# A change to a kernel

A Trainium2 kernel in raw Bass. Each change is traced through the code before it is run; then its result is given, and at the end why.

## The inputs

From the reference program:

~~~python
D_MODEL = 1024
BATCH = 1
SEQ = 512
DEPTH = 1
CTX_LEN = 256
GRID_W = 64
GDN_HEADS = 4
GDN_HEAD_DIM = 128
GDN_WIDTH = GDN_HEADS * GDN_HEAD_DIM
CONV_W = 5
CHUNK = 64
ROPE_BASE = 10000.0
NA_HEADS = 8
NA_HEAD_DIM = 64
NA_WIDTH = NA_HEADS * NA_HEAD_DIM
NA_ROWS = 8
NA_COLS = 16
MIX_WIDTH = GDN_WIDTH + NA_WIDTH
IN_COLS = 4 * GDN_WIDTH + 4 * GDN_HEADS + 3 * NA_WIDTH
N_EXPERTS = 16
CAPACITY_FACTOR = 2
D_EXPERT = 1024
EPS = 1e-6
DEPTH_2 = 2
N_META = 16
D_MIX = D_MODEL
D_POOL = D_MIX // 4
D_CONV = D_MIX // 4
D_RET = D_MIX - D_POOL - D_CONV
POOL_WINDOWS = (2, 4, 8, 16)
N_POOL_GROUPS = len(POOL_WINDOWS)
POOL_GROUP = D_POOL // N_POOL_GROUPS
CONV_WIDTH = 31
RET_HEADS = 4
RET_HEAD_DIM = D_RET // RET_HEADS
D_FF = ((8 * D_MODEL // 3 + 63) // 64) * 64
D_IN = D_POOL + 2 * D_CONV + 4 * D_RET
DEEPNORM_ALPHA = (2.0 * DEPTH_2) ** 0.25
DEEPNORM_BETA = (8.0 * DEPTH_2) ** -0.25
LN_EPS = 1e-5
_drawn_inputs = setup_inputs
def setup_inputs(seed=0):
    out = dict(first_inputs(seed))
    for name, value in second_inputs(seed + 1).items():
        if name != "x":
            out[name + "_2"] = value
    return out
def setup_inputs(seed=0):
    import zlib
    import numpy as np
    out = dict(_drawn_inputs(seed))
    spreads = {}
    factors = {'b_mod': 3.33,
     'norm_ffn': 2.715,
     'a_log': 3.447,
     'gdn_norm': 3.768,
     'na_rpb': 8.0,
     'pool_scale_2': 5.206,
     'conv_db_2': 8.0,
     'conv_ln_g_2': 6.159,
     'conv_ln_b_2': 8.0,
     'ret_gn_g_2': 5.336}
    for name, (base, spread) in spreads.items():
        noise = np.random.default_rng([zlib.crc32(name.encode()), seed]).standard_normal(out[name].shape)
        drawn = base * np.exp(spread * noise) if base else spread * noise
        out[name] = __import__('jax').numpy.asarray(drawn.astype(out[name].dtype))
    for name, factor in factors.items():
        out[name] = (out[name] * factor).astype(out[name].dtype)
    return out
~~~

## The kernel

This version passes the check below. Parts that the changes do not touch are left out, as marked.

~~~python
import numpy as np
import concourse.bass as bass
from concourse import mybir
from contextlib import ExitStack
F32 = mybir.dt.float32
F32R = mybir.dt.float32r
U32 = mybir.dt.uint32
ALU = mybir.AluOpType
ACT = mybir.ActivationFunctionType
AX = mybir.AxisListType
P = 128
D = 1024
DK = D // P
T, TC = 512, 256
TT, TCT, NT = T // P, TC // P, (T + TC) // P
HG, DH = 4, 128
HN, DN = 8, 64
GRID = 64
ROWS = T // GRID
# ... lines 20 to 23 left out
HALFP, NLEV = 64, 6
# ... lines 25 to 32 left out
L = T + NMETA
# ... lines 34 to 43 left out
RH, RD = 4, 128
# ... lines 45 to 53 left out
def table1():
    p = np.arange(P)[:, None]
    f = np.arange(P)[None, :]
    t = {"ident": p == f, "ones": np.ones((P, P)), "le": p <= f, "ge": p >= f, "lt": p < f, "gt": p > f}
    q, h = p % HALFP, f[:, 0:HALFP]
    t["half_ident"] = q == h
    for d in range(2):
        for lev in range(NLEV):
            b = 1 << lev
# ... lines 63 to 68 stand in the diff
    col = (tok % GRID)[:, :, None] * inv
    cos = np.concatenate([np.cos(row), np.cos(row), np.cos(col), np.cos(col)], -1)
    sin = np.concatenate([-np.sin(row), np.sin(row), -np.sin(col), np.sin(col)], -1)
    t["cos"], t["sin"] = cos.reshape(P, -1), sin.reshape(P, -1)
    t["iota"] = np.broadcast_to(np.arange(CAP) + 1, (P, CAP))
    t["fold"] = p % 32 == f[:, 0:16]
    return {k: np.asarray(v, np.float32) for k, v in t.items()}
def table2():
    t = {}
    t["ident"] = np.eye(P)
# ... lines 79 to 105 left out
    out, at = {}, 0
# ... lines 107 to 112 left out
        self.arena, self.at, self.end, self.base = arena, start, end, base
# ... lines 114 to 123 left out
class PhaseSems:
    def __init__(self, nc):
        self.nc, self.stack, self.held = nc, ExitStack(), []
    def __call__(self, name):
        s = self.stack.enter_context(self.nc.semaphore(name))
        self.held.append(s)
        return s
    def clear(self, sp):
        for s in self.held:
# ... lines 133 to 148 left out
        PS = ctx.enter_context(nc.psum_tensor("PS", [P, 8, 512], F32))
# ... lines 150 to 157 left out
        B = E["high_map"] = Map(E["high"], HIGH, TOTAL, HIGH)
# ... lines 159 to 163 left out
def first_block(E):
    nc, A, arena, PS, slots = (E[k] for k in ("nc", "A", "arena", "PS", "slots"))
# ... lines 166 to 168 left out
    B = Map(arena, RING * SLOT, E["TOTAL"])
    tab = B.take(n1)
    B.at = RING * SLOT + HT_AT
    C = {k: tab[:, a:a + n] for k, (a, n) in o1.items()}
# ... lines 173 to 185 left out
    S = Map(arena, RING1 * SLOT, RING * SLOT)
# ... lines 187 to 190 left out
    R = Map(arena, rest_at, E["TOTAL"])
# ... lines 192 to 236 left out
    def mod_biased(dve, j, bank):
        dve.wait_ge(part_ps, j + 1)
        dve.wait_ge(bias_in, 32 * (j // 4 + 1))
        nc.vector.tensor_tensor(part_of(j), PS[:, bank, :], brow[:, j % 4, :], ALU.add).then_inc(part_sb, 1)
# ... lines 241 to 248 left out
    def diagonal(dve, n, a, b):
        dve.wait_ge(sq_done, n + 1)
        nc.vector.tensor_scalar(rstd[:, a:b], ss[:, a:b], 1.0 / D, EPS, ALU.mult, ALU.add).then_inc(sq_sum, 1)
# ... lines 252 to 254 left out
        nc.vector.tensor_tensor(dg[:, a:b, :], over(C["ident"], b - a), spread(rstd[:, a:b], P), ALU.mult).then_inc(dg_sb, 1)
# ... lines 256 to 261 left out
    with nc.Block("modulate") as block:
# ... lines 263 to 281 left out
        def _(act):
            act.dma_start(sel, A["sel"].rearrange("p (a n) -> p a n", a=2)).then_inc(sel_in, 16)
            act.dma_start(C["ident"], A["tab1"][:, 0:P]).then_inc(ident_in, 16)
# ... lines 285 to 366 left out
def attention(E, V):
    nc, A, arena, PS, slots = (E[k] for k in ("nc", "A", "arena", "PS", "slots"))
    sem = V["sem"]
    used, C, hT, yT, sm = E["used"], V["C"], V["hT"], V["yT"], V["sm"]
    chunk_wait, load_chunk = V["chunk_wait"], V["load_chunk"]
    R = Map(arena, V["rest_at"], E["TOTAL"])
# ... lines 373 to 375 left out
    S = Map(arena, RING1 * SLOT, RING * SLOT)
# ... lines 377 to 412 left out
    with nc.Block("na_project") as block:
# ... lines 414 to 428 left out
        def _(pe):
            for g, (kind, m) in enumerate(groups):
# ... lines 431 to 464 left out
                first, second = mod_step(g)
# ... lines 466 to 476 left out
        def evacuate(eng, e, g, done):
# ... lines 478 to 485 left out
            dst = (nqT[:, m, :] if q else nkT[:, m, TC:]).rearrange("p (c r) -> p r c", r=ROWS)
# ... lines 487 to 491 left out
        def _(dve):
# ... lines 493 to 495 left out
            for g in range(len(groups)):
# ... lines 497 to 500 left out
                first, second = mod_step(g)
                if second is not None:
                    dve.wait_ge(mod_ps, second - M0 + 1)
                    row = OUTROW[second // 2][:, (second % 2) * 512:(second % 2 + 1) * 512]
                    if second // 2 == 4:
                        if second == 8:
                            dve.wait_ge(nffn_in, 16)
                        nc.vector.scalar_tensor_tensor(row, PS[:, 7, :], 1.0, nffn[:, (second % 2) * 512:(second % 2 + 1) * 512],
                                                       ALU.add, ALU.mult).then_inc(mod_sb, 1)
                    else:
                        nc.vector.tensor_copy(row, PS[:, 7, :]).then_inc(mod_sb, 1)
                if first is not None:
                    if first >= M0 + 2:
                        dve.wait_ge(mod_ps, first - M0 - 1)
# ... lines 515 to 547 left out
    with nc.Block("na_attend") as block:
        @block.sync
        def _(sp):
            sp.dma_start(nvs[0:64, :, :], nv[64:128, TCT:NT - 1, :]).then_inc(nvs_in, 16)
            sp.dma_start(nvs[64:128, :, :], nv[0:64, TCT + 1:NT, :]).then_inc(nvs_in, 16)
# ... lines 553 to 584 left out
                            last = nc.tensor.transpose(turned(e)[:, t * P:(t + 1) * P], sc[:, j % SCN, e * W + t * P:e * W + (t + 1) * P], C["ident"])
# ... lines 586 to 666 left out
def spread(ap, n):
    return ap.unsqueeze(2).to_broadcast([P, ap.shape[1], n])
def over(ap, h):
    return ap.unsqueeze(1).to_broadcast([ap.shape[0], h, ap.shape[1]])
def heads(ap, h=HG):
    return ap.rearrange("p (h d) -> p h d", h=h)
def delta_rule(E, V):
    nc, A, arena, PS, slots = (E[k] for k in ("nc", "A", "arena", "PS", "slots"))
    sem = PhaseSems(nc)
    used, C, hT, yT, sm = E["used"], V["C"], V["hT"], V["yT"], V["sm"]
    chunk_wait, load_chunk = V["chunk_wait"], V["load_chunk"]
    R = Map(arena, V["rest_at"], E["TOTAL"])
    ktok, qT, kT = R.take(NT, 512), R.take(HG, T), R.take(HG, NT * P)
    sq = R.take(2, 512)
    S = Map(arena, RING1 * SLOT, RING * SLOT)
    vtok, gate = S.take(NT, 512), S.take(TT, 512)
    s_at = S.at
    RAW = 2 + TC + 2 + T + 2
    OUTW = TC + 2 + T
# ... lines 686 to 703 left out
    tiles = {"q": list(range(TCT, NT)), "k": list(range(NT)), "v": list(range(NT))}
    trs = ([("T", "k", t) for t in tiles["k"]] + [("T", "q", t) for t in tiles["q"]] +
           [("B", "k", t) for t in tiles["k"]] + [("T", "v", t) for t in tiles["v"]] +
           [("B", "q", t) for t in tiles["q"]])
    tri = {x: i for i, x in enumerate(trs)}
# ... lines 709 to 711 left out
    def acc_col(t):
        return t * P if t < TCT else 2 + t * P
    EARLY, LATE = Map(arena, s_at, RING * SLOT), Map(arena, V["ht_at"], V["ht_at"] + DK * NT * P)
    X = Map(arena, 0, SLOT)
    B = [{}, {}]
    for k, where in ([(k, EARLY) for k in ("DE", "Lm", "DX", "LT0", "XT")] + [(k, LATE) for k in ("GA", "AT0", "vb", "kbe", "kd", "qv")] +
                     [(k, X) for k in ("AT1", "LT1", "St")]):
        for d in range(2):
            B[d][k] = heads(where.take(512))
    for d in range(2):
        B[d]["GD"] = heads(sq[:, d, :])
    for d in range(2):
        for k, full in (("Xc", "DX"), ("XTc", "DX"), ("Ac", "GA")):
            at = HG * HALFP if k == "XTc" else 0
            B[d][k] = B[d][full].rearrange("p h n -> p (h n)")[:, at:at + HG * HALFP].rearrange("p (h n) -> p h n", h=HG)
    HALVES = (slice(0, HALFP), slice(HALFP, P))
    FAR = [HALVES, HALVES[::-1]]
    PAIRS = (slice(0, 2), slice(2, HG))
    MIXED = (0, 2, 1, 3)
    def held(h, i):
        return HALVES[i if h < 2 else 1 - i]
    def paired(ap):
# ... lines 734 to 739 stand in the diff
    ORDER = [list(range(NT)), [1, 0, 5, 4, 3, 2]]
    INC, STRICT_G, STRICT_L, BACK = ["le", "ge"], ["gt", "lt"], ["gt", "lt"], ["gt", "lt"]
    nq = 24
    eg, ed, gl, nbe = (sm[:, 620 + 48 * i:668 + 48 * i] for i in range(4))
    NS, NLEV_X = NLEV, NLEV - 1
    def quarters(ap):
        return ap[:, 0:HG * HALFP].rearrange("p (h n) -> p h n", h=HG)
    def col(x, d, t):
        return x[:, d * nq + t * HG:d * nq + t * HG + HG]
    def latent(d, s):
        return ORDER[d][s] >= TCT
# ... lines 751 to 754 left out
    (g_sb, k_sb, dm_sb, am_sb, x0_sb, de_sb, ae_sb, lt_sb, vn_sb, o_cp, l_sb, xt0_sb, a_sb, x_sb, xt_sb, at_sb, s_sb, o_add,
     ks_sb, qs_sb, r_sb, sg_sb) = ([sem(f"{x}{d}") for d in range(2)] for x in (
         "g_sb", "k_sb", "dm_sb", "am_sb", "x0_sb", "de_sb", "ae_sb", "lt_sb", "vn_sb", "o_cp", "l_sb", "xt0_sb", "a_sb",
         "x_sb", "xt_sb", "at_sb", "s_sb", "o_add", "ks_sb", "qs_sb", "r_sb", "sg_sb"))
    (d_ps, ad_ps, kk_ps, lt_ps, a_ps, x_ps, xt_ps, ks_ps, qk_ps, qs_ps, vn_ps, o_ps, ds_ps) = ([sem(f"{x}{d}") for d in range(2)] for x in (
        "d_ps", "ad_ps", "kk_ps", "lt_ps", "a_ps", "x_ps", "xt_ps", "ks_ps", "qk_psd", "qs_ps", "vn_ps", "o_psd", "ds_ps"))
# ... lines 761 to 763 left out
    osq = {2: heads(X.take(512)), 1: heads(X.take(512)), 3: B[0]["GA"], 0: B[0]["DX"]}
    def dbank(d, s):
        return 4 * d + 3 if s else (3, 1)[d]
    def spread_decay(pool, s):
        for d in range(2):
            if s >= 2:
                pool.wait_ge(ds_ps[d], s - 1)
            t = ORDER[d][s]
            nc.gpsimd.tensor_tensor(B[d]["GD"], spread(g[:, t, d * HG:d * HG + HG], P), over(C[STRICT_G[d]], HG),
                                    ALU.mult).then_inc(g_sb[d], 1)
    def mask_decay(pool, s):
        for d in range(2):
            t, b = ORDER[d][s], B[d]
            pool.wait_ge(de_sb[d], s + 1)
            nc.gpsimd.tensor_tensor(b["DE"], b["DE"], over(C[STRICT_L[d]], HG), ALU.mult)
            nc.gpsimd.drain()
            nc.gpsimd.tensor_tensor(b["DE"], b["DE"], spread(nb[:, t, d * HG:d * HG + HG], P), ALU.mult)
            nc.gpsimd.drain().then_inc(dm_sb[d], 1)
        for d in range(2):
            b = B[d]
            if latent(d, s):
                pool.wait_ge(ae_sb[d], s - 1)
                nc.gpsimd.tensor_tensor(b[f"AT{s % 2}"], b[f"AT{s % 2}"], over(C[INC[d]], HG), ALU.mult).then_inc(am_sb[d], 1)
    def first_inverse(pool, s):
        for d in range(2):
            b = B[d]
            pool.wait_ge(l_sb[d], s + 1)
            if s:
                pool.wait_ge(a_ps[d], NS * s)
            for r in HALVES:
                nc.gpsimd.drain()
                nc.gpsimd.tensor_tensor(b["Xc"][r, :, :], b["Lm"][r, :, r], over(C[f"lev{d}_0"][r, :], HG), ALU.mult)
            nc.gpsimd.drain()
            nc.gpsimd.tensor_tensor(b["Xc"], b["Xc"], over(C["half_ident"], HG), ALU.add).then_inc(x0_sb[d], 1)
    def state_keys(pe, s):
        for d in range(2):
            t = ORDER[d][s]
            pe.wait_ge(s_sb[d], s)
            if s >= 3:
                pe.wait_ge(o_cp[d], s - 2)
            for h in range(HG):
                last = nc.tensor.matmul(PS[:, 4 * d + 3, h * P:(h + 1) * P], kT[:, h, t * P:(t + 1) * P], B[d]["St"][:, h, :], start=True, stop=True)
# ... lines 806 to 812 left out
    def decay_turned(pe, s):
        for d in range(2):
            if latent(d, s):
                pe.wait_ge(de_sb[d], s + 1)
                for h in range(HG):
                    last = nc.tensor.matmul(PS[:, dbank(d, s), h * P:(h + 1) * P], B[d]["GD"][:, h, :], C[INC[d]], start=True, stop=True)
                last.then_inc(ad_ps[d], 1)
    def key_products(pe, s):
        for d in range(2):
            t = ORDER[d][s]
            if latent(d, s):
                pe.wait_ge(ae_sb[d], s - 1)
            else:
                pe.wait_ge(de_sb[d], s + 1)
            for h in range(HG):
                kh = kT[:, h, t * P:(t + 1) * P]
                last = nc.tensor.matmul(PS[:, dbank(d, s), h * P:(h + 1) * P], kh, kh, start=True, stop=True)
            last.then_inc(kk_ps[d], 1)
    def turn_lower(pe, s):
        for d in range(2):
            pe.wait_ge(l_sb[d], s + 1)
# ... lines 834 to 846 stand in the diff
        for d in range(2):
            if latent(d, s):
                act.wait_ge(ad_ps[d], s - 1)
                nc.scalar.activation(B[d][f"AT{s % 2}"], heads(PS[:, 4 * d + 3, :]), ACT.Exp).then_inc(ae_sb[d], 1)
        turned_lower(act, s)
    def lower(dve, s):
        for d in range(2):
            b = B[d]
            dve.wait_ge(kk_ps[d], s + 1)
# ... lines 856 to 858 left out
            nc.vector.tensor_tensor(b["Lm"], heads(PS[:, dbank(d, s), :]), b["DE"], ALU.mult).then_inc(l_sb[d], 1)
    def first_inverse_turned(dve, s):
        for d in range(2):
            b = B[d]
            dve.wait_ge(lt_sb[d], s + 1)
            for p in PAIRS:
                for i, r in enumerate(HALVES):
                    nc.vector.tensor_tensor(b["XTc"][held(p.start, i), p, :], b[f"LT{s % 2}"][r, p, r], over(C[f"lev{d}_0T"][r, :], 2), ALU.mult)
        nc.vector.drain()
# ... lines 868 to 873 stand in the diff
            for n in range(MODR + 6, W1N):
                load_chunk(sp, n)
            V["sem"].clear(sp)
        @block.gpsimd
        def _(pool):
            nc.gpsimd.memset(raw, 0.0).then_inc(pad_zero, 1)
            for c in "kq":
                for t in tiles[c]:
                    i = nt0[c] + tiles[c].index(t)
# ... lines 883 to 885 left out
                    src = qtok[:, t - TCT, :] if c == "q" else ktok[:, t, :]
# ... lines 887 to 893 left out
        def _(pe):
# ... lines 895 to 915 left out
            def transposes(kind, c):
                if kind == "T":
                    pe.wait_ge(silu_done, CHT * (cidx[c] + 1))
                for t in tiles[c]:
# ... lines 920 to 924 left out
                    for m in range(CHT):
                        if kind == "T":
                            src = acc[:, m, acc_col(t):acc_col(t) + P]
                        else:
                            src = (qtok[:, t - TCT, :] if c == "q" else ktok[:, t, :])[:, m * P:(m + 1) * P]
                        last = nc.tensor.transpose(PS[:, 4 + u % 4, m * P:(m + 1) * P], src, C["ident"])
# ... lines 931 to 945 left out
            transposes("T", "k")
            project(5, 9)
            transposes("T", "q")
# ... lines 949 to 952 left out
            pe.wait_ge(tk_sb, tri["T", "v", 0])
            for d in range(2):
                gd = g[:, :, d * HG:d * HG + HG]
                for i, m in enumerate((INC[d], BACK[d], "ones")):
# ... lines 957 to 969 left out
        def _(act):
# ... lines 971 to 995 left out
            def evac_tr(kind, c):
                for t in tiles[c]:
# ... lines 998 to 1000 left out
                    if kind == "B":
                        dst = qT[:, :, (t - TCT) * P:(t - TCT + 1) * P] if c == "q" else kT[:, :, t * P:(t + 1) * P]
                        nc.scalar.activation(dst, heads(src), ACT.Copy).then_inc(tk_sb, 1)
                    else:
                        dst = qtok[:, t - TCT, :] if c == "q" else (ktok if c == "k" else vtok)[:, t, :]
# ... lines 1006 to 1057 left out
        def _(dve):
            dve.wait_ge(small_in, 16 * 5)
            def conv(c):
                ci = cidx[c]
                lo = 2 + TC if c == "q" else 0
                for m in range(CHT):
# ... lines 1064 to 1066 left out
                    for w in range(CONV):
                        if w:
                            nc.vector.drain()
                        src, dst, k = raw[:, m, lo + w:OUTW + w], acc[:, m, lo:], convw[:, wcol[c] + m, w:w + 1]
# ... lines 1071 to 1075 left out
            def sums(c):
                n = len(tiles[c])
                for t in range(n):
                    i = nt0[c] + t
                    dve.wait_ge(sq_sb, i + 1)
                    nc.vector.reduce_sum(ssn[:, 4 * t:4 * t + 4], heads(sq[:, i % 2, :]), AX.X).then_inc(ss_sb, 1)
                nc.vector.drain()
                nc.vector.tensor_scalar(ssn[:, 0:4 * n], ssn[:, 0:4 * n], EPS, None, ALU.add).then_inc(nrm_ready, 1)
# ... lines 1084 to 1120 left out
            nc.vector.scalar_tensor_tensor(g.rearrange("p t n -> p (t n)"), g.rearrange("p t n -> p (t n)"), 0.0,
                                           t0.rearrange("p t n -> p (t n)"), ALU.max, ALU.add)
# ... lines 1123 to 1125 left out
            nc.vector.tensor_tensor(g, g, alog.unsqueeze(1).to_broadcast([P, NT, 8]), ALU.mult)
# ... lines 1127 to 1130 left out
            for d in range(2):
                nc.vector.tensor_tensor(nbe[:, d * nq:(d + 1) * nq].rearrange("p (t h) -> p t h", t=NT),
                                        eg[:, d * nq:(d + 1) * nq].rearrange("p (t h) -> p t h", t=NT),
                                        nb[:, :, d * HG:d * HG + HG], ALU.mult)
            nc.vector.drain().then_inc(pre_ready, 1)
            lower(dve, 0)
            first_inverse_turned(dve, 0)
# ... lines 1138 to 1141 left out
    with nc.Block("delta") as block:
        @block.gpsimd
        def _(pool):
            def output_added(s):
                for d in range(2):
                    b, o = B[d], heads(o_at[ORDER[d][s] - TCT])
                    pool.wait_ge(o_cp[d], s - 1)
                    pool.wait_ge(qs_sb[d], s - 1)
                    nc.gpsimd.tensor_tensor(o, o, b["kbe"], ALU.add)
                    if s >= 4:
                        nc.gpsimd.drain()
                        nc.gpsimd.tensor_tensor(o, o, b["GD"], ALU.add)
                    nc.gpsimd.drain().then_inc(o_add[d], 1)
            pool.wait_ge(pre_ready, 1)
            for s in range(NT):
# ... lines 1157 to 1160 left out
                for d in range(2):
                    t, b = ORDER[d][s], B[d]
                    if s:
                        pool.wait_ge(ds_ps[d], s)
                    nc.gpsimd.tensor_tensor(b["vb"], heads(vtok[:, t, :]), spread(beta[:, t, d * HG:d * HG + HG], P), ALU.mult)
                    if s + 1 < NT:
                        nc.gpsimd.tensor_tensor(b["kd"], heads(ktok[:, t, :]), spread(col(ed, d, t), P), ALU.mult)
                    nc.gpsimd.drain().then_inc(k_sb[d], 1)
                for d in range(2):
                    b = B[d]
                    if s:
                        pool.wait_ge(ks_sb[d], s)
                        nc.gpsimd.tensor_tensor(b["vb"], b["vb"], b["kbe"], ALU.add)
# ... lines 1174 to 1177 left out
                if 0 < s < NT - 1:
                    for d in range(2):
                        b, t = B[d], ORDER[d][s]
                        if latent(d, s):
                            pool.wait_ge(qs_ps[d], s - 1)
                        else:
                            pool.wait_ge(ks_ps[d], s)
                        nc.gpsimd.tensor_tensor(b["St"], b["St"], spread(col(gl, d, t), P), ALU.mult).then_inc(sg_sb[d], 1)
            for t in range(TT):
                nc.gpsimd.tensor_tensor(heads(gate[:, t, :]), heads(gate[:, t, :]), over(gnw, HG), ALU.mult)
            nc.gpsimd.drain().then_inc(gate_w, 1)
            for t in FORD:
                d = 0 if t >= 2 else 1
                pool.wait_ge(o_add[d], FORD.index(t) // 2 + 3)
                nc.gpsimd.tensor_tensor(osq[t], heads(o_at[t]), heads(o_at[t]), ALU.mult).then_inc(fin_sq, 1)
        @block.tensor
        def _(pe):
            for s in range(NT):
                for lev in range(1, NS + 1):
                    for d in range(2):
                        b, q = B[d], 4 * d
# ... lines 1199 to 1206 stand in the diff
                            pe.wait_ge(x_sb[d], NLEV_X * s + lev - 1)
                        for h in MIXED:
                            if lev < NS:
                                for i, r in enumerate(HALVES):
                                    last = nc.tensor.matmul(head_bank(q + 1, h)[held(h, i), :], b[f"LT{s % 2}"][r, h, r], b["Xc"][r, h, :],
                                                            start=True, stop=True)
                            else:
                                near, far = FAR[d]
                                last = nc.tensor.matmul(PS[far, q + 2, h * HALFP:(h + 1) * HALFP], b[f"LT{s % 2}"][near, h, far], b["Xc"][near, h, :], start=True, stop=True)
                        last.then_inc(a_ps[d], 1)
                    for d in range(2):
                        t, q = ORDER[d][s], 4 * d
                        if lev == NS and latent(d, s):
                            for h in range(HG):
                                last = nc.tensor.matmul(PS[:, q + 1, h * P:(h + 1) * P], kT[:, h, t * P:(t + 1) * P],
# ... lines 1222 to 1231 stand in the diff
                            for h in MIXED:
                                for i, r in enumerate(HALVES):
                                    at = held(h, i)
                                    last = nc.tensor.matmul(head_bank(q + 1, h)[r, :], b["XTc"][at, h, :], b["Ac"][at, h, :], start=True, stop=True)
                            last.then_inc(x_ps[d], 1)
                        for h in range(HG):
                            dst = PS[:, q, h * HALFP:(h + 1) * HALFP]
                            if lev < NS:
                                for r in HALVES:
                                    last = nc.tensor.matmul(dst[r, :], b["Ac"][r, h, :], b["XTc"][r, h, :], start=True, stop=True)
                            else:
# ... lines 1243 to 1248 stand in the diff
                        if lev == 2:
                            decay(pe, s + 1)
                        elif lev == 3:
                            decay_turned(pe, s + 1)
                        elif lev == 4:
                            key_products(pe, s + 1)
# ... lines 1255 to 1267 stand in the diff
                    if s + 1 < NT:
                        pe.wait_ge(lt_sb[d], s + 2)
                    elif s:
                        pe.wait_ge(ks_sb[d], s)
                    for h in range(HG):
# ... lines 1273 to 1278 stand in the diff
                        pe.wait_ge(at_sb[d], s - 1)
# ... lines 1280 to 1286 stand in the diff
                    if latent(d, s):
                        for h in range(HG):
                            last = nc.tensor.matmul(PS[:, obank(d, s), h * P:(h + 1) * P], b[f"AT{s % 2}"][:, h, :], b["qv"][:, h, :],
                                                    start=True, stop=True)
                        last.then_inc(o_ps[d], 1)
            for d in range(2):
                pe.wait_ge(qs_sb[d], NT - 2)
            for t in (2, 3):
                for hf in range(OUTC):
                    chunk_wait(pe, W1N - OUTC + hf)
# ... lines 1297 to 1300 left out
            for t in FORD:
                for h in range(HG):
                    last = nc.tensor.transpose(PS[:, FBANK[t], h * P:(h + 1) * P], o_at[t][:, h * P:(h + 1) * P], C["ident"])
                last.then_inc(fin_ps, 1)
        @block.scalar
        def _(act):
            for s in range(NT):
                for d in range(2 if s else 0):
                    t, b = ORDER[d][s], B[d]
# ... lines 1310 to 1312 left out
                    for h in range(HG):
# ... lines 1314 to 1317 left out
                for d in range(2):
                    act.wait_ge(vn_ps[d], s + 1)
                    nc.scalar.activation(B[d]["qv"], heads(PS[:, 4 * d + 3, :]), ACT.Copy).then_inc(vn_sb[d], 1)
                for d in range(2):
                    t, b, q = ORDER[d][s], B[d], 4 * d
                    if latent(d, s):
                        act.wait_ge(qs_ps[d], s - 1)
                        act.wait_ge(r_sb[d], s + 1)
                        for h in range(HG):
                            nc.scalar.activation(b["kbe"][:, h, :], PS[:, q + 2, h * P:(h + 1) * P], ACT.Copy, scale=col(eg, d, t)[:, h:h + 1])
                        nc.scalar.drain().then_inc(qs_sb[d], 1)
                for d in range(2):
                    if latent(d, s) and s + 1 < NT:
                        act.wait_ge(o_ps[d], s - 1)
                        o = B[d]["GD"] if s >= 4 else heads(o_at[ORDER[d][s] - TCT])
                        nc.scalar.activation(o, heads(PS[:, obank(d, s), :]), ACT.Copy).then_inc(o_cp[d], 1)
# ... lines 1334 to 1336 left out
        def _(dve):
            for s in range(NT):
                for lev in range(1, NS + 1):
                    for d in range(2):
                        b, q = B[d], 4 * d
                        dve.wait_ge(a_ps[d], NS * s + lev)
                        if lev < NS:
                            mask = C[f"lev{d}_{lev}"].unsqueeze(1).unsqueeze(1).to_broadcast([P, 2, 2, HALFP])
                            nc.vector.tensor_tensor(paired(b["Ac"]), two_banks(q + 1), mask, ALU.mult).then_inc(a_sb[d], 1)
# ... lines 1346 to 1348 left out
                    if lev == NS - 1 and s + 1 < NT:
                        lower(dve, s + 1)
                    for d in range(2):
                        if lev == NS and latent(d, s):
# ... lines 1353 to 1355 left out
                            nc.vector.tensor_tensor(at, heads(PS[:, 4 * d + 1, :]), at, ALU.mult).then_inc(at_sb[d], 1)
                    for d in range(2):
                        b, q = B[d], 4 * d
                        if lev < NS:
                            dve.wait_ge(x_ps[d], NLEV_X * s + lev)
                            nc.vector.tensor_tensor(paired(b["Xc"]), paired(b["Xc"]), two_banks(q + 1), ALU.add).then_inc(x_sb[d], 1)
                        dve.wait_ge(xt_ps[d], NS * s + lev)
                        if lev < NS - 1:
                            nc.vector.tensor_tensor(b["XTc"], b["XTc"], quarters(PS[:, q, :]), ALU.add).then_inc(xt_sb[d], 1)
                        elif lev < NS:
                            for p in PAIRS:
                                for i, r in enumerate(HALVES):
                                    at = held(p.start, i)
                                    nc.vector.tensor_tensor(b["XT"][r, p, r], b["XTc"][at, p, :], quarters(PS[at, q, :])[:, p, :], ALU.add)
                            nc.vector.drain().then_inc(xt_sb[d], 1)
                        else:
# ... lines 1372 to 1378 stand in the diff
                        o = heads(o_at[t - TCT])
                        dve.wait_ge(qs_sb[d], s - 1)
                        dve.wait_ge(o_add[1 - d], 1)
                        nc.vector.tensor_tensor(o, o, b["kbe"], ALU.add)
# ... lines 1383 to 1392 stand in the diff
                dve.wait_ge(o_ps[d], NT - 2)
                nc.vector.tensor_tensor(o, o, heads(PS[:, obank(d, NT - 1), :]), ALU.add).then_inc(o_add[d], 1)
            def summed(t):
                dve.wait_ge(fin_sq, FORD.index(t) + 1)
                nc.vector.reduce_sum(ssn[:, 4 * t:4 * t + 4], osq[t], AX.X)
            def gated(t):
                nc.vector.tensor_tensor(heads(o_at[t]), heads(o_at[t]), heads(gate[:, t, :]), ALU.mult)
            summed(2)
            summed(1)
# ... lines 1402 to 1407 left out
            nc.vector.tensor_scalar(ssn[:, 0:16], ssn[:, 0:16], 1.0 / DH, EPS, ALU.mult, ALU.add).then_inc(fin_ss, 1)
# ... lines 1409 to 1413 left out
            for t in FORD:
                nc.vector.tensor_tensor(heads(o_at[t]), heads(o_at[t]), spread(ssn[:, 4 * t:4 * t + 4], P), ALU.mult)
            nc.vector.drain().then_inc(fin_o, 1)
            for n, t in enumerate(FORD):
                dve.wait_ge(fin_ps, n + 1)
                nc.vector.tensor_copy(yT[:, 0:4, t * P:(t + 1) * P], heads(PS[:, FBANK[t], :]))
    E["delta_sems"] = sem
def experts(E, V):
    nc, A, arena, PS, slots = (E[k] for k in ("nc", "A", "arena", "PS", "slots"))
    sem = PhaseSems(nc)
    used, arrived, C, yT, sm = E["used"], E["arrived"], V["C"], V["yT"], V["sm"]
    GT1, A2, SH2, GT2 = V["GT1"], V["A2"], V["SH2"], V["GT2"]
    chunk_wait = V["chunk_wait"]
    R = Map(arena, V["rest_at"], E["TOTAL"])
# ... lines 1428 to 1434 left out
    ye, hs, hid = GT1, A2, SH2
    S = Map(arena, V["ht_at"], V["ht_at"] + DK * NT * P)
    tmp = S.take(2, 512)
    sqs = S.take(D)
    S.at = V["ht_at"] + TT * NE * CAP
    affT, work, code = S.take(T), S.take(T), S.take(T)
# ... lines 1441 to 1447 left out
    x_in2, r_in, y_ps, x1_done, ss_done, rt, rt_sq, h2_done, lt_ps, lgs_sb = (sem(x) for x in (
# ... lines 1449 to 1454 left out
    with nc.Block("route") as block:
# ... lines 1456 to 1469 left out
        def _(pe):
# ... lines 1471 to 1482 left out
                        last = nc.tensor.transpose(PS[:, 4 * half + t, i * P:(i + 1) * P], h2[:, t, k * P:(k + 1) * P], C["ident"])
                    last.then_inc(ht_ps, 1)
            def logits(t):
# ... lines 1486 to 1491 left out
                nc.tensor.drain().then_inc(lt_ps, 1)
# ... lines 1493 to 1515 left out
                last = nc.tensor.transpose(PS[0:NE, 5, t * P:(t + 1) * P], aff[:, t, :], C["ident"])
            last.then_inc(aft_ps, 1)
            for _ in range(15):
                nc.tensor.matmul(PS[:, 7, :], C["ident"], h2T[:, 0, :], start=True, stop=True)
            pe.wait_ge(code_done, 1)
            for t in range(TT):
                last = nc.tensor.transpose(PS[:, 6, t * P:(t + 1) * P], code[:, t * P:(t + 1) * P], C["ident"])
            last.then_inc(ct_ps, 1)
        @block.scalar
        def _(act):
# ... lines 1526 to 1532 left out
            def turned(n):
                t = YORD[n]
                for half in range(2):
                    act.wait_ge(ht_ps, 2 * n + half + 1)
                    nc.scalar.activation(h2T[:, half * 4:half * 4 + 4, t * P:(t + 1) * P], heads(PS[:, 4 * half + t, :]), ACT.Copy).then_inc(ht_sb, 1)
            def logits(n):
                act.wait_ge(lt_ps, n + 1)
# ... lines 1540 to 1556 left out
        def _(dve):
# ... lines 1558 to 1568 left out
            def normed(n):
                t = YORD[n]
                dve.wait_ge(ss_done, n + 1)
                nc.vector.tensor_scalar(rstd[:, n:n + 1], ss[:, n:n + 1], 1.0 / D, EPS, ALU.mult, ALU.add).then_inc(rt, 1)
# ... lines 1573 to 1577 left out
                nc.vector.tensor_tensor(h2[:, t, :], h2[:, t, :], SH2, ALU.add).then_inc(h2_done, 1)
# ... lines 1579 to 1632 left out
    with nc.Block("experts") as block:
# ... lines 1634 to 1699 left out
                    last = nc.tensor.transpose(PS[:, 2, t * P:(t + 1) * P], ow[:, t, :], C["ident"])
# ... lines 1701 to 1706 left out
                        last = nc.tensor.transpose(PS[:, 6 + half, f * P:(f + 1) * P], hid[:, c:c + P], C["ident"])
# ... lines 1708 to 1778 left out
        def _(dve):
# ... lines 1780 to 1790 left out
            def combined(i, cs=range(2 * TT)):
                for c in cs:
# ... lines 1793 to 1795 left out
                    nc.vector.tensor_tensor(x, x, PS[:, c % 2, :], ALU.add).then_inc(cb_sb, 1)
            def pair(i, last=False):
                own_weights(i)
                for j in range(2):
                    (a, b) = OWN[j]
                    for half in range(2):
                        lo, hi = half * 512, (half + 1) * 512
                        dve.wait_ge(hs_sb, 4 * i + (2 * j + half + 1))
                        nc.vector.tensor_tensor(hid[a:b, lo:hi], hs[a:b, lo:hi], PS[a:b, 2 + 2 * j + half, :], ALU.mult).then_inc(hid_sb, 1)
# ... lines 1805 to 1821 left out
            def variance(t):
                dve.wait_ge(sq_done, t + 1)
                nc.vector.tensor_scalar(rstd[:, t:t + 1], ss[:, t:t + 1], 1.0 / D, EPS, ALU.mult, ALU.add).then_inc(va_sb, 1)
            def diagonal(t):
# ... lines 1826 to 1828 left out
                nc.vector.tensor_scalar(diag[:, t, :], C["ident"], rstd[:, t:t + 1], None, ALU.mult).then_inc(dg_sb, 1)
# ... lines 1830 to 1853 left out
CSIZE, PIECES = [], []
# ... lines 1855 to 1880 left out
NS = len(PIECES)
# ... lines 1882 to 1887 left out
def second_block(E):
    nc, A, PS, arrived = (E[k] for k in ("nc", "A", "PS", "arrived"))
# ... lines 1890 to 1894 left out
    B, tab, res, lnin = E["high_map"], E["tab2"], E["res"], E["lnin"]
    C = {k: tab[:, a:a + n] for k, (a, n) in o2.items()}
# ... lines 1897 to 1901 left out
    B.at = -(-B.at // 8) * 8
# ... lines 1903 to 1907 left out
    B.at = -(-B.at // 8) * 8
# ... lines 1909 to 1921 left out
    qT, kT, sg, v = M3.take(RH, L), M3.take(RH, L), M3.take(RH, L), M3.take(5, 512)
# ... lines 1923 to 1929 left out
    def bank(b, h=None):
# ... lines 1931 to 1937 left out
    class Sig:
        def __init__(self, name, per, first=0):
            self.sem, self.per, self.first = sem(name), per, first
        def wait(self, eng, l, n):
            eng.wait_ge(self.sem, n if l is None else l * self.per + (self.first + n))
    class LnSig:
        def __init__(self, name, per, first=None):
# ... lines 1945 to 1978 left out
    def quads(b, at, x, first, last, mean="mean_d"):
# ... lines 1980 to 2025 left out
    def ln_dve(dve, l, uu, evacuate):
# ... lines 2027 to 2031 left out
        def low(k):
            ln_h.wait(dve, l, uu, k + 1)
            nc.vector.scalar_tensor_tensor(h_lo[:, k, :], res[:, k, :], ln_shift(l, uu)[:, k:k + 1], h_hi[:, k, :].bitcast(F32),
                                           ALU.add, ALU.subtract).then_inc(ln_lv.sem, 1)
# ... lines 2036 to 2053 left out
        nc.vector.scalar_tensor_tensor(vq, PS[:, stat_bank(l, uu) + 1, 0:QN], LN_EPS, dsq, ALU.add, ALU.subtract).then_inc(ln_e.sem, 1)
# ... lines 2055 to 2119 left out
        c, at, n = PIECES[j]
# ... lines 2121 to 2137 left out
    def product(b, w, x, first, last, fin=False):
# ... lines 2139 to 2235 left out
    def ffn_dve(dve, l, w):
        fin = final(l, w)
        for g, (f0, nf) in enumerate(GROUPS):
# ... lines 2239 to 2250 left out
            def evacuate(m, apart=4):
# ... lines 2252 to 2254 left out
                nc.vector.scalar_tensor_tensor(toks(res[:, m, :], fin), sums(2 * (m % apart), fin), 0.5, toks(res[:, m, :], fin),
                                               ALU.mult, ALU.add).then_inc(dn_sb.sem, 1)
# ... lines 2257 to 2456 left out
    def mix_act(act, l):
# ... lines 2458 to 2497 left out
        def head_out(h):
            ro_ps.wait(act, l, h + 1)
            nc.scalar.activation(halves(qT[:, h, :]), PS[:, 4:6, 0:LH], ACT.Copy).then_inc(ro_sb.sem, 1)
        def group_square(h):
            gc_sb.wait(act, l, h + 1)
            nc.scalar.activation(sq2[h % 2], qT[:, h, :], ACT.Square).then_inc(gq_sb.sem, 1)
# ... lines 2504 to 2532 left out
    def mix_pool(pool, l):
# ... lines 2534 to 2539 left out
        for i in range(8):
            rope_s.wait(pool, l, i + 1)
            x = (kT if i % 2 else qT)[:, i // 2, :]
            nc.gpsimd.tensor_tensor(x, x, ropet[:, i % 2, :], ALU.add).then_inc(kq_sb.sem, 1)
            if i % 2:
                split_pool(pool, l, S_MIX + 5 + i // 2)
        for t in range(2):
            taken(pool, l, "xp", t)
            x, s, r = xp[:, t, :], win2[:, 0, :], win2[:, 1, :]
            src, sh, dst = x, 1, s
            for step in range(2 if t == 0 else 4):
                nc.gpsimd.tensor_tensor(dst[:, 2 * sh:], src[:, 2 * sh:], src[:, sh:544 - sh], ALU.add)
                nc.gpsimd.drain()
                src, sh, dst = dst, 2 * sh, (r if dst is s else s)
# ... lines 2554 to 2573 left out
    def mix_dve(dve, l):
# ... lines 2575 to 2617 left out
        nc.vector.tensor_scalar(mstat[2], PS[:, unit_bank("cq", 0), 0:QN], LN_EPS, None, ALU.add).then_inc(u_v.sem, 1)
# ... lines 2619 to 2637 left out
        def group_centre(h):
            gm_ps.wait(dve, l, h + 1)
            nc.vector.tensor_tensor(halves(qT[:, h, :]), halves(qT[:, h, :]), bank(GN_BANK[h]), ALU.subtract).then_inc(gc_sb.sem, 1)
        def group_eps(h):
            gv_ps.wait(dve, l, h + 1)
            nc.vector.tensor_scalar(mstat[h % 2], PS[:, GN_BANK[h], 0:QN], LN_EPS, None, ALU.add).then_inc(ge.sem, 1)
# ... lines 2644 to 2646 left out
        def group_scale(h):
            gb_ps.wait(dve, l, h + 1)
            nc.vector.tensor_tensor(halves(qT[:, h, :]), halves(qT[:, h, :]), bank(GN_BANK[h]), ALU.mult).then_inc(gz.sem, 1)
            nc.vector.drain()
            nc.vector.scalar_tensor_tensor(qT[:, h, :], qT[:, h, :], pr["gn"][:, h:h + 1], sg[:, h, :], ALU.mult, ALU.mult).then_inc(gy_sb.sem, 1)
# ... lines 2652 to 2675 left out
        def evacuate(m):
            wo_ps.wait(dve, l, m + 1)
            ah_sb.wait(dve, l, DK + m + 1)
            nc.vector.tensor_tensor(halves(res[:, m, :]), halves(res[:, m, :]), bank(OUT_BANK[m % 2]), ALU.add).then_inc(wo_sb.sem, 1)
# ... lines 2680 to 2684 left out
        return nc.tensor.transpose(PS[:, b + t, k % 4 * P:(k % 4 + 1) * P], hT[:, k, s:s + P], C["ident"])
# ... lines 2686 to 2688 left out
    with nc.Block("layers") as block:
        @block.sync
        def _(sp):
            for n in range(RAW, NL * LAYC):
                l0, c0 = divmod(n - RAW, LAYC)
                sp.wait_ge(w_l.sem, l0 * NS + sum(p[0] <= c0 for p in PIECES))
# ... lines 2695 to 2789 left out
        at = W1N + WEN + LAYC * l
# ... lines 2791 to 2848 left out
    row = np.arange(P)[:, None] % 32
# ... lines 2850 to 2864 left out
        at = toe[:, :, NCOL * t:NCOL * (t + 1), KCOL[t]:KCOL[t] + KEYS // ROWS][:, rel]
# ... lines 2866 to 2888 left out
~~~

## The check

Each version is built for the chip and then run in the instruction-level simulator with its race detector on. The run must end, and the outputs must be finite and agree with the reference within bounds. A version can fail by a data race, a semaphore race, a deadlock, NaN or inf, wrong values, a read of memory that it has not written, or a refusal by the build. The simulator fills memory that was never written with NaN and refuses most reads of bytes that still belong to an earlier tile.

## Change 1, to the kernel above

~~~diff
--- before.py
+++ after.py
@@ -63,6 +63,8 @@
             below = q > h if d == 0 else q < h
             t[f"lev{d}_{lev}"] = (q // (2 * b) == h // (2 * b)) & (q // b != h // b) & below
     t["lev0_0T"], t["lev1_0T"] = t["lev1_0"], t["lev0_0"]
+    for d in range(2):
+        t[f"first{d}T"] = t[f"lev{d}_0T"] | t["half_ident"]
     tok = (np.arange(TT)[None, :] * P + np.arange(P)[:, None]).astype(np.float32)
     inv = (np.float32(10000.0) ** (-np.arange(32, dtype=np.float32) / np.float32(32))).astype(np.float32)
     row = np.floor(tok / GRID)[:, :, None] * inv
@@ -734,6 +736,8 @@
         return ap.rearrange("p (b h) n -> p b h n", b=2)
     def two_banks(b):
         return PS[:, b:b + 2, 0:2 * HALFP].rearrange("p b (h n) -> p b h n", h=2)
+    def first_banks(d):
+        return PS[:, 4 * d:4 * d + 4, :].rearrange("p (b x) n -> p b x n", b=2)[:, :, 0, 4 * HALFP:6 * HALFP]
     def head_bank(b, h):
         return PS[:, b + h // 2, h % 2 * HALFP:(h % 2 + 1) * HALFP]
     o_at = [EARLY.take(512) for _ in range(TT)]
@@ -834,13 +838,20 @@
             for h in range(HG):
                 last = nc.tensor.transpose(PS[:, dbank(d, s), h * P:(h + 1) * P], B[d]["Lm"][:, h, :], C["ident"])
             last.then_inc(lt_ps[d], 1)
+    def turn_quarters(d, hs):
+        for h in hs:
+            for i, r in enumerate(HALVES):
+                dst = first_banks(d)[held(h, i), h // 2, h % 2 * HALFP:(h % 2 + 1) * HALFP]
+                nc.tensor.matmul(dst, C["ident"][r, r], C["ident"][r, r], start=True, stop=False)
+                last = nc.tensor.matmul(dst, B[d]["Lm"][r, h, r], C["ident"][r, r], start=False, stop=True)
+        return last
     def decay_exp(act, s):
         for d in range(2):
             act.wait_ge(d_ps[d], s + 1)
             nc.scalar.activation(B[d]["DE"], heads(PS[:, dbank(d, s), :]), ACT.Exp).then_inc(de_sb[d], 1)
     def turned_lower(act, s):
         for d in range(2):
-            act.wait_ge(lt_ps[d], s + 1)
+            act.wait_ge(lt_ps[d], max(1, 2 * s))
             nc.scalar.activation(B[d][f"LT{s % 2}"], heads(PS[:, dbank(d, s), :]), ACT.Copy).then_inc(lt_sb[d], 1)
     def prepare(act, s):
         decay_exp(act, s)
@@ -868,6 +879,11 @@
         for d in range(2):
             b = B[d]
             nc.vector.tensor_tensor(b["XTc"], b["XTc"], over(C["half_ident"], HG), ALU.add).then_inc(xt0_sb[d], 1)
+    def first_inverse_quarters(dve, s):
+        for d in range(2):
+            dve.wait_ge(lt_ps[d], 2 * s + 1)
+            mask = C[f"first{d}T"].unsqueeze(1).unsqueeze(1).to_broadcast([P, 2, 2, HALFP])
+            nc.vector.tensor_tensor(paired(B[d]["XTc"]), first_banks(d).rearrange("p b (h n) -> p b h n", h=2), mask, ALU.mult).then_inc(xt0_sb[d], 1)
     with nc.Block("gdn_project") as block:
         @block.sync
         def _(sp):
@@ -1199,8 +1215,6 @@
                         if lev == 1:
                             pe.wait_ge(lt_sb[d], s + 1)
                             pe.wait_ge(x0_sb[d], s + 1)
-                            if s:
-                                pe.wait_ge(s_sb[d], s)
                             if s > 2:
                                 pe.wait_ge(qs_sb[d], s - 2)
                         else:
@@ -1222,10 +1236,16 @@
                                                         qT[:, h, (t - TCT) * P:(t - TCT + 1) * P], start=True, stop=True)
                             last.then_inc(qk_ps[d], 1)
                     for d in range(2):
+                        if lev == NS and s + 1 < NT:
+                            pe.wait_ge(xt_sb[d], NS * s + NS - 1)
+                            turn_quarters(d, (0, 1))
+                    for d in range(2):
                         b, q = B[d], 4 * d
                         pe.wait_ge(a_sb[d], NS * s + lev)
                         if lev == 1:
                             pe.wait_ge(xt0_sb[d], s + 1)
+                            if s:
+                                pe.wait_ge(s_sb[d], s)
                         else:
                             pe.wait_ge(xt_sb[d], NS * s + lev - 1)
                         if lev < NS:
@@ -1243,6 +1263,9 @@
                                 near, far = FAR[d]
                                 last = nc.tensor.matmul(dst[near, :], b["Ac"][far, h, :], b["XT"][far, h, far], start=True, stop=True)
                         last.then_inc(xt_ps[d], 1)
+                    for d in range(2):
+                        if lev == NS and s + 1 < NT:
+                            turn_quarters(d, (2, 3)).then_inc(lt_ps[d], 1)
                     if lev == 1 and s:
                         state_keys(pe, s)
                     if s + 1 < NT:
@@ -1255,13 +1278,6 @@
                         elif lev == 5:
                             turn_lower(pe, s + 1)
                 for d in range(2):
-                    t, b, q = ORDER[d][s], B[d], 4 * d
-                    if latent(d, s):
-                        for h in range(HG):
-                            last = nc.tensor.matmul(PS[:, q + 2, h * P:(h + 1) * P], qT[:, h, (t - TCT) * P:(t - TCT + 1) * P], b["St"][:, h, :],
-                                                    start=True, stop=True)
-                        last.then_inc(qs_ps[d], 1)
-                for d in range(2):
                     b, q = B[d], 4 * d
                     pe.wait_ge(xt_sb[d], NS * s + NS)
                     pe.wait_ge(r_sb[d], s + 1)
@@ -1273,6 +1289,15 @@
                         last = nc.tensor.matmul(PS[:, q + 3, h * P:(h + 1) * P], b["XT"][:, h, :], b["vb"][:, h, :], start=True, stop=True)
                     last.then_inc(vn_ps[d], 1)
                 for d in range(2):
+                    t, b, q = ORDER[d][s], B[d], 4 * d
+                    if s + 1 < NT:
+                        pe.wait_ge(xt0_sb[d], s + 2)
+                    if latent(d, s):
+                        for h in range(HG):
+                            last = nc.tensor.matmul(PS[:, q + 2, h * P:(h + 1) * P], qT[:, h, (t - TCT) * P:(t - TCT + 1) * P], b["St"][:, h, :],
+                                                    start=True, stop=True)
+                        last.then_inc(qs_ps[d], 1)
+                for d in range(2):
                     b, q = B[d], 4 * d
                     pe.wait_ge(vn_sb[d], s + 1)
                     if latent(d, s):
@@ -1280,7 +1305,7 @@
                     if s + 1 < NT:
                         pe.wait_ge(k_sb[d], s + 1)
                         for h in range(HG):
-                            last = nc.tensor.matmul(PS[:, q + 1, h * P:(h + 1) * P], b["kd"][:, h, :], b["qv"][:, h, :], start=True, stop=True)
+                            last = nc.tensor.matmul(PS[:, q, h * P:(h + 1) * P], b["kd"][:, h, :], b["qv"][:, h, :], start=True, stop=True)
                         last.then_inc(ds_ps[d], 1)
                 for d in range(2):
                     b = B[d]
@@ -1372,7 +1397,7 @@
                             near, far = FAR[d]
                             nc.vector.tensor_copy(b["XT"][near, :, far], quarters(PS[near, q, :])).then_inc(xt_sb[d], 1)
                 if s + 1 < NT:
-                    first_inverse_turned(dve, s + 1)
+                    first_inverse_quarters(dve, s + 1)
                 for d in range(2):
                     t, b, q = ORDER[d][s], B[d], 4 * d
                     if s + 1 == NT:
@@ -1383,10 +1408,10 @@
                         continue
                     dve.wait_ge(ds_ps[d], s + 1)
                     if s == 0:
-                        nc.vector.tensor_copy(b["St"], heads(PS[:, q + 1, :])).then_inc(s_sb[d], 1)
+                        nc.vector.tensor_copy(b["St"], heads(PS[:, q, :])).then_inc(s_sb[d], 1)
                     else:
                         dve.wait_ge(sg_sb[d], s)
-                        nc.vector.tensor_tensor(b["St"], b["St"], heads(PS[:, q + 1, :]), ALU.add).then_inc(s_sb[d], 1)
+                        nc.vector.tensor_tensor(b["St"], b["St"], heads(PS[:, q, :]), ALU.add).then_inc(s_sb[d], 1)
             nc.vector.drain()
             for d in range(2):
                 o = heads(o_at[ORDER[d][NT - 1] - TCT])
~~~

### Trace

1. The diff in order.
 - `table1` gains `first0T` and `first1T`, 64 columns each.
 - `first_banks(d)` views banks 4d and 4d+2, columns 256:384.
 - `turn_quarters` adds PE matmuls from `Lm` and `C["ident"]` into that view.
 - `turned_lower` now waits `lt_ps` at `max(1, 2 * s)`.
 - `first_inverse_quarters` (DVE) writes `XTc` from PSUM and increments `xt0_sb`.
 - The lev 1 wait on `s_sb` moves from the a-products to the x/xt products.
 - `turn_quarters` runs at lev NS: heads 0,1 before the xt products, heads 2,3 after them, incrementing `lt_ps`.
 - The `qs_ps` matmuls move after `vn_ps`, behind a new `xt0_sb` wait.
 - The `ds_ps` product moves from bank q+1 to bank q, and its two readers follow.
 - DVE calls `first_inverse_quarters` in place of `first_inverse_turned` inside the loop.

2. Table. `lev{d}_0T` aliases arrays built with `&` of comparisons, hence boolean. `half_ident` is `q == h`, boolean [128, 64]. The `|` is legal, and the result is cast to float32. Shown columns: 6·128 + 64 + 12·64 + 2·64 + 2·512 + 64 + 16 = 2832, now 2960. `tab` precedes `B.at = RING * SLOT + HT_AT`; the definition of `HT_AT` and the table packer are left out, so whether 512 bytes per partition fit cannot be formed. `ident` is still first, so `A["tab1"][:, 0:P]` holds.

3. Values. `PS[:, 4d:4d+4, :]` split b=2, x index 0, gives banks 4d and 4d+2, 128 columns each. Head h goes to bank 4d + 2·(h//2), columns 256 + 64·(h%2), rows `held(h, i)`. The first matmul gives IᵀI = I; the second adds Lm[r,h,r]ᵀ·I. Old code placed `LT[r, p, r]` in the same `held` rows, times `lev_0T`, plus the identity. The new mask keeps lev_0T entries and the diagonal. `Lm`'s diagonal is zero, since `DE` was multiplied by the strict mask, so the diagonal is exactly 1. Mask rows repeat with period 64, so swapped halves do not matter. Same numbers.

4. Does any `start=True` damage an accumulation? The PSUM page of the Trainium skill says `first_mm` clears bits over bank × quadrants, not data. Each pair of start and accumulate is adjacent with the same `dst`, so nothing falls between them. Later starts (head 1, then lev 6 xt in columns 0:256 of bank q) clear only bits of finished results. The data remain.

5. `lt_ps` counts. `turn_lower(0)` makes 1. Step s=0: `turn_lower(1)` at lev 5 makes 2, `turn_quarters` makes 3. s=1: 4, 5. s=4: 10, 11. s=5: neither runs. ACT waits `max(1,2s)`: s=0 needs 1, s=1 needs 2, s=5 needs 10. DVE waits 2s+1: s=1 needs 3, s=5 needs 11. All increments come from PE, whose matmuls complete in program order, so each threshold names one increment. `xt0_sb` gets 1 from `first_inverse_turned(dve, 0)`, then one per step; lev 1 waits s+1, and qs waits s+2 only when s+1<NT. These agree.

6. Is `Lm` ready at lev 6 and safe from overwriting? `turn_lower(s+1)` waits `l_sb >= s+2` at lev 5 on the same queue. The next writer, `lower(dve, s+2)`, waits `kk_ps`, incremented by `key_products` at lev 4 of the following step, behind all the `turn_quarters` matmuls in PE order. Closed.

7. Bank q before heads 0,1: the last reader is DVE at lev 5, and `pe.wait_ge(xt_sb[d], NS * s + NS - 1)` stands ahead, with the drain carrying that increment. Bank q+2 before heads 2,3: the lev 6 a-product sits there; its evacuation lines are partly left out, but `pe.wait_ge(a_sb[d], NS * s + lev)` runs for both d first.

8. Row tiles in bank q. Heads 0,1 write rows r→r; the lev 6 xt goes far→near, so for d=0 row tile 0, then row tile 1, write quadrants 0 and 1 of bank 0. The PSUM page warns that different row tiles must not write one bank × quadrant at once. Between them for d=0 lie eight d=1 matmuls and the `a_sb` wait; for d=1, the waits and four d=0 matmuls. No explicit semaphore proves the first group complete. What would order them is that matmuls start and complete in program order with work between; this remains a small hazard. In bank q+2, a-product rows near→far and heads 2,3 rows r→opposite use the same row tile per quadrant.

9. After DVE's new read. Who next writes banks q and q+2? The vn product goes to q+3, behind `lt_sb >= s+2`. The qs product writes q+2 behind the new `xt0_sb >= s+2`. The ds product writes q later on the same queue, after that wait and after `xt_sb >= NS*s+NS`, which covers the XT copy. The wait sits outside the `latent` test, so non-latent steps 0 and 1 are covered too.

10. The removed lev 1 wait. It protected q+1 from being overwritten while DVE read ds. Now the a-products write q+1 and q+2; after a latent step q+1's last reader is DVE's multiply of the qk product, covered by `at_sb` in the previous step, and q+2's is ACT's read of qs, covered by the kept `qs_sb` wait. Bank q is first rewritten by the xt products, behind the moved `s_sb >= s`. `state_keys` has its own `s_sb` wait.

11. Does `obank` collide with bank q? Its definition is left out. `state_keys` waits `o_cp >= s-2` from s=3 before writing bank 4d+3, which points to bank 4d+3 for steps 2 to 4. Step 5 has no ds product.

12. `XTc` writes: its last PE readers are the lev 5 products, and DVE has waited `xt_ps` at lev 6 before. The next DVE use is at lev 1 of the next step, after `xt_ps`, which itself needs `xt0_sb`. Operands: one PSUM input, an SBUF mask, an SBUF output; [P,2,2,64] as in the existing `two_banks` call.

13. Cycle hunt. PE waits `xt0_sb` s+2; DVE needs `lt_ps` 2s+3, already issued, plus lev 6 xt, also issued. DVE then waits ds, which PE issues afterwards. Pool scales `St` after `qs_ps >= s-1`, before `sg_sb`, which DVE needs; the qs product still precedes ds on PE. ACT takes vn before qs, matching the new PE order. `St` is unscaled when qs reads it. No cycle.

14. Weighing. No fault is shown. The residual risks are the unseen table room and the row-tile adjacency in bank q. The riskiest new access is DVE's read of banks 4d and 4d+2, closed by `pe.wait_ge(xt0_sb[d], s + 2)` ahead of qs and ds. The forecast is a pass.

Verdict before the run: it passes the check (chance of passing: 82 in 100).

### Result

The version failed with a data race.

~~~text
PsumBankConflict: PSUM bank conflict (core 0): PE WRITE(PS) and the earlier PE WRITE(PS) both use PSUM bank 0, partitions 0-31, and nothing orders them: the earlier instruction is PE instruction #1246 and engine PE is only synchronized with PE instructions through #1236. PSUM collision: two Tensor Engine matmuls from different row tiles (stationary operands at SBUF partitions 0 and 64, tiling mode 64x64) write the same PSUM bank quadrant (partitions 0-63 and 0-63) without ordering. The PE array runs different row tiles of one tiling mode concurrently; on trn2 this is NRT error 1004 (PSUM_COLLISION) at 4 or more fp32 columns per matmul and silently wrong sums at 1-2 columns.
Prior Instruction I-3358 :  PE Matmult out=[dt.float32@PS_set+320:[[4096, 64], [1, 64]]] in=[dt.float32@arena_49_set+24576:[[53100, 64], [1, 64]], dt.float32@arena_49_set+18560:[[53100, 64], [1, 64]]] start_tensor_calc=False stop_tensor_calc=True tile_size=(64, 64) tile_position=(0, 0) 
Current Instruction I-3372 :  PE Matmult wait:S[xt_sb0]>=5 out=[dt.float32@PS_set:[[4096, 64], [1, 64]]] in=[dt.float32@arena_49_set+3419968:[[53100, 64], [1, 64]], dt.float32@arena_49_set+3426896:[[53100, 64], [1, 64]]] start_tensor_calc=True stop_tensor_calc=True tile_size=(64, 64) tile_position=(64, 0) 
~~~

## Trying a fix

Step 8 found this hazard but trusted queue order. `turn_quarters(0, (0, 1))` ends in #1246, row tile 0; the xt product uses row tile 64. Its `a_sb` wait reaches only #1236, the last direction-0 a-product. The quarters must precede the matmul incrementing `a_ps`.

~~~diff
--- before.py
+++ after.py
@@ -1220,4 +1220,7 @@
                         else:
                             pe.wait_ge(x_sb[d], NLEV_X * s + lev - 1)
+                        if lev == NS and s + 1 < NT:
+                            pe.wait_ge(xt_sb[d], NS * s + NS - 1)
+                            turn_quarters(d, (0, 1))
                         for h in MIXED:
                             if lev < NS:
@@ -1236,8 +1239,4 @@
                                                         qT[:, h, (t - TCT) * P:(t - TCT + 1) * P], start=True, stop=True)
                             last.then_inc(qk_ps[d], 1)
-                    for d in range(2):
-                        if lev == NS and s + 1 < NT:
-                            pe.wait_ge(xt_sb[d], NS * s + NS - 1)
-                            turn_quarters(d, (0, 1))
                     for d in range(2):
                         b, q = B[d], 4 * d
~~~

The quarters now stand before the lev 6 a-products, so `a_ps`, DVE's wait on it and PE's `a_sb` wait order them before the xt products in both directions. The earlier `xt_sb` wait needs only lev 5 work already issued, so no cycle arises, and no count changes. Heads 2,3 in bank q+2 keep the a-products' row tiles per quadrant. A fault that appears only in a later step, or left-out lines, remain the risk. Chance of passing: 86 in 100.

The patched version passed the check.

The pass confirms the cause and cures the fault: `a_ps` now follows the quarters, so the unchanged `a_sb` wait covers them. Nothing was run on a chip. "ends in #1246" is false: #1246 is the sixth of eight matmuls in `turn_quarters(0, (0, 1))`. The level 6 a-products of a direction now also stand behind its level 5 `xt_sb` wait, which gives up their overlap with DVE's adds into `XT`. The lines in which `a_sb` is incremented at level 6 are left out; that this increment follows `a_ps` rests on the message, which has PE synchronized through #1236. No other place needs mending.

## Why change 1 failed

The PSUM page of the Trainium skill decides the case: software must synchronise matmuls of different row tiles that write one bank × quadrant. Before the change, the last write there ahead of the level 6 xt products was level 5's, and PE had waited on `xt_sb` for DVE's read of it. The page measures error 1004 for such a collision at four or more columns; these have 64. On a chip the harm is possible, but whether the pair overlaps in time was not run.

The trace in hindsight. Step 8 reached the exact place and weighed it wrongly, as "a small hazard". It admitted "No explicit semaphore proves the first group complete", then reasoned that matmuls "start and complete in program order with work between". That does not keep two row tiles apart: the TensorE page describes tiles running concurrently in the array.

The `a_sb` wait that it counted as separation orders only the a-products issued before `turn_quarters`, and the level 5 `xt_sb` wait reaches no further. Its counts of eight and four matmuls in between are right but are not an order. The same `a_sb` wait does serve once the quarters precede the a-products, as in the patched version.

Step 14 kept the adjacency only as a residual risk beside "No fault is shown", and wrongly named DVE's read of banks 4d and 4d+2 the riskiest new access. The bank q+2 half of step 8 holds: there each quadrant is written from one row tile. The `lt_ps` values of step 5 and the 2832 columns of step 2 stand.

To carry over. When a change puts partial-array matmuls into a PSUM bank that other matmuls use, compare the stationary start partitions per quadrant. If two matmuls of one tiling mode differ there, require a semaphore chain from the first write's completion to the second or an explicit drain between them, since queue order is not enough.
